# A change to a kernel

A Trainium2 kernel in raw Bass. Each change is traced through the code before it is run; then its result is given, and at the end why.

## The inputs

From the reference program:

~~~python
D_MODEL = 1024
BATCH = 1
SEQ = 2048
DEPTH = 1
MEM_LEN = 256
MLA_HEADS = 8
QK_NOPE_DIM = 64
QK_ROPE_DIM = 32
V_HEAD_DIM = 64
Q_LORA_RANK = 256
KV_LORA_RANK = 128
ROPE_THETA = 10000.0
Q_BLOCK = 128
CONV_WIDTH = 512
CONV_KSIZE = 3
XATTN_HEADS = 4
XATTN_HEAD_DIM = 128
N_GROUPS = 8
EXPERTS_PER_GROUP = 8
N_EXPERTS = N_GROUPS * EXPERTS_PER_GROUP
TOP_K_IN_GROUP = 2
EXPERT_FF = 256
DISPATCH_BLOCK = 128
N_BRANCHES = 2
EPS = 1e-6
COL_CQ = Q_LORA_RANK
COL_CKV = COL_CQ + KV_LORA_RANK
COL_KROPE = COL_CKV + QK_ROPE_DIM
COL_CONV = COL_KROPE + 3 * CONV_WIDTH
IN_COLS = COL_CONV + N_BRANCHES * D_MODEL
kernel_name = "hybrid_mla_shortconv_gated_hmoe_block"
~~~

The reference program's inputs, by name, type and shape:

~~~text
x: float32 [1, 2048, 1024]
mem: float32 [1, 256, 1024]
positions: int32 [1, 2048]
g_mix: float32 [1, 1024]
w_in: float32 [1, 1024, 4000]
b_gate: float32 [1, 2048]
g_cq: float32 [1, 256]
w_uq: float32 [1, 256, 768]
g_ckv: float32 [1, 128]
w_ukv: float32 [1, 128, 1024]
conv_w: float32 [1, 3, 512]
w_branch_a: float32 [1, 512, 1024]
w_branch_b: float32 [1, 512, 1024]
w_out: float32 [1, 1024, 1024]
g_xattn: float32 [1, 1024]
g_mem: float32 [1, 1024]
w_q_mem: float32 [1, 1024, 512]
w_kv_mem: float32 [1, 1024, 1024]
w_o_mem: float32 [1, 512, 1024]
g_moe: float32 [1, 1024]
w_router_group: float32 [1, 1024, 8]
b_router_group: float32 [1, 8]
w_router_expert: float32 [1, 1024, 64]
b_router_expert: float32 [1, 64]
w_gate_up: float32 [1, 64, 1024, 512]
w_down: float32 [1, 64, 256, 1024]
g_final: float32 [1024]
~~~

## The kernel

This version passes the check below. Parts that the changes do not touch are left out, as marked.

~~~python
import math
from contextlib import ExitStack
import numpy as np
import concourse.bass as bass
from concourse import mybir
P = 128
D = 1024
KD = D // P
T = 2048
NT = T // P
CH = 512
CM = 256
# ... lines 13 to 48 left out
    def sem(self, name):
        return self.ctx.enter_context(self.nc.semaphore(f"{self.tag}_{name}"))
# ... lines 51 to 65 left out
def norm_transpose(nc, tag, cst, src, g, hT, nt, rows_out=None, ask=None):
    R = min(4, nt)
    with ExitStack() as ctx:
        s_ = Scope(nc, ctx, tag)
# ... lines 70 to 76 left out
        x_in = [s_.sem(f"x_in{i}") for i in range(R)]
# ... lines 78 to 83 left out
        def tiles(eng, step, ahead):
# ... lines 85 to 87 left out
            if nt > R:
                with eng.Fori(0, nt // R - 1) as t:
# ... lines 90 to 97 left out
        def _(sp):
            def load(t, s):
                if not isinstance(t, int) or t > 0 or s >= R:
                    sp.wait_ge(norm_done, R * t + (s - R + 1))
                sp.dma_start(xr[:, s % R, :], src[bass.ds(P * R * t + P * s, P), :]).then_inc(x_in[s % R], 16)
# ... lines 103 to 114 left out
            if nt > R:
                with sp.Fori(0, nt // R - 1) as t:
# ... lines 117 to 125 left out
        def _(act):
            act.wait_ge(eps_set, 1)
            def squares(t, s):
                act.wait_ge(x_in[s % R], 16 * t + 16 * (s // R + 1))
# ... lines 130 to 167 left out
def front(nc, cst, vec, x, g_mix, w_slabs, pos, w_uq, w_uk, w_uv, gates_d, conv_d, qn_d, qr_d, kn_d, kr_d, v_d):
# ... lines 169 to 174 left out
    with ExitStack() as ctx:
        s_ = Scope(nc, ctx, "fr")
# ... lines 177 to 213 left out
        x_in = [s_.sem(f"x_in{i}") for i in range(4)]
# ... lines 215 to 220 left out
        w_hi, w_lo, mm_done, evac, y_done, conv_step, angle_step, pos_in, sin_done, signed = (s_.sem(n) for n in (
            "w_hi", "w_lo", "mm", "evac", "y_done", "conv_step", "angle_step", "pos_in", "sin_done", "signed"))
# ... lines 223 to 229 left out
        def x_landed(ti):
            return (x_in[ti], 16) if ti < 4 else (x_in[ti % 2], 16 * (2 + (ti - 4) // 2))
# ... lines 232 to 236 left out
        def _(sp):
            def weights(n):
                if n < N * NC_:
                    if n >= 2:
                        sp.wait_ge(w_lo, n - 1)
# ... lines 242 to 297 left out
        def _(pe):
# ... lines 299 to 304 left out
            def slab(q, n):
# ... lines 306 to 308 left out
                pe.wait_ge(w_lo, i + 1)
# ... lines 310 to 371 left out
        def _(act):
            def high(i):
                if i < N * NC_:
                    act.wait_ge(w_ready[i % 2], 16 * (i // 2 + 1))
                    if i >= 2:
                        act.wait_ge(mm_done, i - 1)
                    nc.scalar.copy(wh[:, i % 2], raw[:, i % 2]).then_inc(w_hi, 1)
# ... lines 379 to 442 left out
            high(0)
            split_out(2)
            high(1)
            split_out(3)
            for q in range(NC_):
                more = q + 1 < NC_
                for n in range(N):
                    i = N * q + n
                    if i > 0:
                        high(i + 1)
# ... lines 453 to 469 left out
        def _(dve):
            V = nc.vector
            def low(i):
                if i < N * NC_:
                    dve.wait_ge(w_hi, i + 1)
                    V.tensor_tensor(wl[:, i % 2], raw[:, i % 2], wh[:, i % 2], ALU.subtract).then_inc(w_lo, 1)
# ... lines 476 to 482 left out
            def split_out(ti):
                Q, tile = ti // TQ, slice(ti % TQ * P, (ti % TQ + 1) * P)
                for e, half in enumerate((1, 0)):
                    dve.wait_ge(out_hi, 2 * ti + e + 1)
                    f = slice(4 * half, 4 * half + 4)
                    ins = V.tensor_tensor(hl[:, Q % 2, f, tile], tp[half][:], hh[:, Q % 2, f, tile], ALU.subtract)
# ... lines 489 to 494 left out
            def angles_start(q):
# ... lines 496 to 499 left out
                link(V.tensor_scalar(ang[:], ang[:], 12582912.0, None, ALU.subtract))
# ... lines 501 to 565 left out
            low(0)
            split_out(2)
            low(1)
            split_out(3)
            for q in range(NC_):
                more = q + 1 < NC_
                for n in range(N):
                    i = N * q + n
                    if i > 0:
                        low(i + 1)
# ... lines 576 to 599 left out
def attention(nc, cst, qn_d, qr_d, kn_d, kr_d, v_d, o_d, l_d,
# ... lines 601 to 613 left out
    with ExitStack() as ctx:
        s_ = Scope(nc, ctx, "at")
# ... lines 616 to 638 left out
        names = ("raw_in", "set", "split_a", "split_p", "st", "hi", "pv", "o_out", "a_mm", "a_max", "mmin", "mhd", "mld", "m_in")
        raw_in, set_, split_a, split_p, st, hi, pv, o_out, a_mm, a_max, mmin, mhd, mld, m_in = (s_.sem(n) for n in names)
        lo = [s_.sem("lo_even"), s_.sem("lo_odd")]
# ... lines 642 to 644 left out
        def heads(eng, run):
            run(0, 0, True, False)
            with eng.Fori(0, H // 2 - 1) as t:
                run(2 * t + 1, 1, True, True)
                run(2 * t + 2, 0, True, True)
            run(H - 1, 1, False, True)
        @block.sync
        def _(sp):
# ... lines 653 to 688 left out
            with sp.Fori(0, H // 2 - 2) as t:
# ... lines 690 to 706 left out
        def _(pe):
            def scores(h, s, u, wait_max):
# ... lines 709 to 716 left out
                pe.wait_ge(hi, NU * h + u + 1)
# ... lines 718 to 724 left out
            def products(h, s, u):
                c, j = cols[u]
                off = max(0, j - 4 * c) * P
                pe.wait_ge(lo[u % 2], NU // 2 * h + u // 2 + 1 + PR // 2)
# ... lines 729 to 775 left out
        def _(act):
# ... lines 777 to 785 left out
            act.sem_inc(hi, RING)
# ... lines 787 to 793 left out
            def head(h, s, more, prev):
                for u in range(NU):
# ... lines 796 to 800 left out
                    nc.scalar.activation(ph[:, u % PR, off:CH], psS[u % RING][:, off:CH], ACT.Exp).then_inc(hi, 1)
# ... lines 802 to 815 left out
        def _(dve):
# ... lines 817 to 822 left out
            dve.sem_inc(lo[1], PR // 2)
            dve.sem_inc(a_max, 2)
            def top(h, s, v):
# ... lines 826 to 833 left out
                V.tensor_reduce(mm_[:].unsqueeze(2), nm[:], AX, ALU.min).then_inc(mmin, 1)
                dve.wait_ge(a_mm, NA * h + v + 1)
                dve.wait_ge(m_in, 32 * h + 16)
                V.tensor_copy(mh[:], psA[b][0:NT, 0:P]).then_inc(mhd, 1)
                dve.wait_ge(mhd, h + 1)
                V.tensor_tensor(ml[:], psA[b][0:NT, 0:P], mh[:], ALU.subtract).then_inc(a_max, 1)
                dve.wait_ge(a_max, NA * h + v + 3)
                dve.sem_inc(mld, 1)
            for n in range(1, PIECES, 2):
                dve.wait_ge(split_a, n + 1)
                t = slice(n % NC_ * CH, (n % NC_ + 1) * CH)
                d, x, r = ((ql, qh, qraw), (kl, kh, kraw))[n // NC_]
                V.tensor_tensor(d[:, 0, t], r[:, t], x[0:QKD, 0, t], ALU.subtract).then_inc(split_p, 1)
            for v in range(NA):
                top(0, 0, v)
            def head(h, s, more, prev):
                for u in range(NU):
                    c, j = cols[u]
                    off = max(0, j - 4 * c) * P
                    r = u % PR
                    if u % 2 == 1:
                        dve.wait_ge(hi, NU * h + u + 1 + RING)
                        V.tensor_tensor(pl[:, r, off:CH], pf[:, r, off:CH], ph[:, r, off:CH], ALU.subtract).then_inc(lo[1], 1)
                    if more:
                        for v in a_at.get(u, []):
                            top(h + 1, 1 - s, v)
                    if not more and u in (24, 26, 28, 30):
                        f = (u - 24) // 2
                        dve.wait_ge(mixer["ar_in"], 48)
                        V.reciprocal(lr[:, f, :], lr[:, f, :]).then_inc(mixer["inverted"], 1)
                    if not more and u == 32:
                        dve.wait_ge(mixer["inverted"], 4)
                        V.tensor_tensor(ar[:], ar[:], lr[:], ALU.mult).then_inc(mixer["divided"], 1)
            heads(dve, head)
        @block.gpsimd
        def _(pool):
            G_ = nc.gpsimd
            pool.sem_inc(lo[0], PR // 2)
            for s in range(2):
                G_.tensor_copy(vh[:, s, :, VD:VD + 2], cst[:, C_ONE:C_ONE + 2].unsqueeze(1).broadcast_to([P, NT, 2])).then_inc(set_, 1)
                G_.tensor_copy(vl[:, s, :, VD:VD + 2], cst[:, C_ONE + 1:C_ONE + 3].unsqueeze(1).broadcast_to([P, NT, 2])).then_inc(set_, 1)
            def split(h, s, n):
                pool.wait_ge(split_a, PIECES * h + n + 1)
                if n < PIECES - 1:
                    t = slice(n % NC_ * CH, (n % NC_ + 1) * CH)
                    d, x, r = ((ql, qh, qraw), (kl, kh, kraw))[n // NC_]
                    G_.tensor_tensor(d[:, s, t], r[:, t], x[0:QKD, s, t], ALU.subtract).then_inc(split_p, 1)
                else:
                    G_.tensor_tensor(vl[:, s, :, 0:VD], vraw[:], vh[:, s, :, 0:VD], ALU.subtract).then_inc(split_p, 1)
            for n in range(0, PIECES, 2):
                split(0, 0, n)
            def head(h, s, more, prev):
                for u in range(NU):
                    c, j = cols[u]
                    off = max(0, j - 4 * c) * P
                    r = u % PR
                    if u % 2 == 0:
                        pool.wait_ge(hi, NU * h + u + 1 + RING)
                        G_.tensor_tensor(pl[:, r, off:CH], pf[:, r, off:CH], ph[:, r, off:CH], ALU.subtract).then_inc(lo[0], 1)
                    if more and u in LO_AT:
                        split(h + 1, 1 - s, LO_AT[u])
                    if not more and u == 36:
                        pool.wait_ge(mixer["in_hi"], 1)
                        G_.tensor_tensor(aT[:, 1], ar[:], aT[:, 0], ALU.subtract).then_inc(mixer["a_lo"], 1)
            heads(pool, head)
def mix(nc, o_d, l_d, conv_d, gates_d, x, w_out, x2_d, wb_raw, wa_raw, wo_lo, ar, lr, aT, mixer):
    NM, NQ = T // CM, CM // P
    PARTS = 4 + 4 + KD
    with ExitStack() as ctx:
        s_ = Scope(nc, ctx, "mx")
        wbp, wap = (s_.sb(n, [P, 2, 4, D], F32R) for n in ("wb", "wa"))
        wop = [s_.sb("wo_hi", [P, KD, D], F32R), wo_lo]
        cv = s_.sb("cv", [P, 4, CM])
        cT = s_.sb("cT", [P, 2, 4, CM], F32R)
        gt = s_.sb("gt", [P, 4, 2, CM])
        mT = s_.sb("mT", [P, 2, KD, CM], F32R)
        m2 = s_.sb("m2", [P, 2, 2, CM])
        xr = s_.sb("xr", [P, NQ, D])
        xo = s_.sb("xo", [P, NQ, D])
        psAB = [s_.ps(f"psAB{i}", [P, CH]) for i in range(4)]
# ... lines 914 to 920 stand in the diff
        g_v = gates_d.rearrange("(a j p) t -> j p a t", a=2, p=P)
        def weight(i):
            if i < 8:
                d, r, k = (wbp, wb_raw, i) if i < 4 else (wap, wa_raw, i - 4)
                return r[:, k, :], None, d[:, 0, k, :], d[:, 1, k, :]
            k = i - 8
# ... lines 927 to 932 stand in the diff
        @block.sync
        def _(sp):
            def rows(c):
                t = bass.ts(c, CM)
                sp.dma_start(ar[:], o_d[:, t].rearrange("(f p) t -> p f t", p=P)).then_inc(ar_in, 16)
                for e in range(2):
                    sp.dma_start(lr[e * VD:(e + 1) * VD, :, :], l_d[e:H:2, t].unsqueeze(0).broadcast_to([VD, H // 2, CM])).then_inc(ar_in, 16)
            def conv(c):
                sp.dma_start(cv[:], conv_d[:, bass.ts(c, CM)].rearrange("(k p) t -> p k t", p=P)).then_inc(cv_in, 16)
            def gates(c, j):
                sp.dma_start(gt[:, j % 4, :, :], g_v[j, :, :, bass.ts(c, CM)]).then_inc(g_in[j % 4], 16)
            def xrows(c):
                sp.dma_start(xr[:], x[bass.ts(c, CM), :].rearrange("(q p) f -> p q f", p=P)).then_inc(x_in, 16)
            sp.sem_inc(stored, 16)
# ... lines 947 to 966 stand in the diff
                    sp.wait_ge(a_lo, c + 1)
                    rows(after)
                    for j in range(4):
                        sp.wait_ge(gated, 16 * c + 2 * j + 14)
                        gates(after, j)
                sp.wait_ge(o_done, 2 * NQ * c + 4 * NQ)
# ... lines 973 to 979 stand in the diff
            pe.sem_inc(o_mm, 2 * NQ)
            def branches(c, first=False):
                for j in range(KD):
# ... lines 983 to 989 stand in the diff
                        w, r = ((wbp, cT), (wap, aT))[a]
                        for i, (x_, y_) in enumerate(((0, 0), (1, 0), (0, 1))):
                            for k in range(4):
                                mm = nc.tensor.matmul(psAB[n % 4][:, 0:CM], w[:, x_, k, j * P:(j + 1) * P], r[:, y_, k, :],
                                                      start=(i == 0 and k == 0), stop=(i == 2 and k == 3))
# ... lines 995 to 1001 stand in the diff
                    for k in range(KD):
                        if n == 0:
                            pe.wait_ge(m_lo, KD * c + k + 3)
                        for i, (x_, y_) in enumerate(((0, 0), (1, 0), (0, 1))):
                            mm = nc.tensor.matmul(psO[n][:], mT[:, x_, k, q * P:(q + 1) * P], wop[y_][:, k, hf * CH:(hf + 1) * CH],
                                                  start=(k == 0 and i == 0), stop=(k == KD - 1 and i == 2))
                    mm.then_inc(o_mm, 1)
            branches(0, True)
            output(0, True)
            with pe.Fori(1, NM) as c:
                branches(c)
                output(c, False)
        @block.scalar
        def _(act):
            def high(i):
                if i < 8:
                    act.wait_ge(ab_in, 32)
                else:
                    act.wait_ge(w_in[i % 4], 16 * ((i - 8) // 4) + 16)
                stage, _src, hi, _lo = weight(i)
                nc.scalar.copy(hi, stage).then_inc(w_hi, 1)
            def conv_high(c):
                act.wait_ge(cv_in, 16 * c + 16)
                nc.scalar.copy(cT[:, 0], cv[:]).then_inc(in_hi, 1)
            def attention_high(c):
                act.wait_ge(divided, c + 1)
                nc.scalar.copy(aT[:, 0], ar[:]).then_inc(in_hi, 1)
            for i in range(4):
                high(i)
# ... lines 1031 to 1049 stand in the diff
            def conv_low(c, n):
                pool.wait_ge(in_hi, n)
                G_.tensor_tensor(cT[:, 1], cv[:], cT[:, 0], ALU.subtract).then_inc(c_lo, 1)
            def inputs(c):
                conv_low(c, 2 * c + 1)
                pool.wait_ge(in_hi, 2 * c + 2)
# ... lines 1056 to 1067 stand in the diff
                    G_.tensor_tensor(mT[:, 1, j, :], m2[:, j % 2, 0, :], mT[:, 0, j, :], ALU.subtract).then_inc(m_lo, 1)
                if more:
                    inputs(c + 1)
            chunks(pool, chunk)
        @block.vector
        def _(dve):
            V = nc.vector
            dve.sem_inc(gated, 4)
            dve.sem_inc(o_done, 2 * NQ)
            def divide(c):
                dve.wait_ge(ar_in, 48 * c + 48)
# ... lines 1079 to 1089 stand in the diff
                    for a in range(2):
                        n = 2 * j + a
                        dve.wait_ge(ab_done, 16 * c + n + 1)
# ... lines 1093 to 1098 stand in the diff
                dve.wait_ge(stored, 16 * c + 16)
                for n in range(2 * NQ):
# ... lines 1101 to 1107 stand in the diff
        ps = [s_.ps(f"ps{i}", [P, CH]) for i in range(6)]
        mm_done, taken = s_.sem("mm"), s_.sem("taken")
        block = ctx.enter_context(nc.Block())
        @block.tensor
        def _(pe):
            pe.wait_ge(w_in, 16)
            for h in range(XH):
                for k in range(KD):
                    mm = nc.tensor.matmul(ps[h][:, 0:MEM], w[:, k, h * XD:(h + 1) * XD], memT[:, k, :], start=(k == 0), stop=(k == KD - 1))
                mm.then_inc(mm_done, 1)
            for b in range(MEM // P):
                for k in range(KD):
                    mm = nc.tensor.matmul(ps[4 + b][:], memT[:, k, b * P:(b + 1) * P], w[:, k, XH * XD:], start=(k == 0), stop=(k == KD - 1))
                mm.then_inc(mm_done, 1)
        @block.vector
        def _(dve):
            for n in range(6):
                dve.wait_ge(mm_done, n + 1)
                if n < 4:
                    nc.vector.tensor_copy(kmT[:, n, :], ps[n][:, 0:MEM]).then_inc(taken, 1)
                else:
                    nc.vector.tensor_copy(vm[:, n - 4, :], ps[n][:]).then_inc(taken, 1)
def cross_attention(nc, cst, vec, kmT, vm, w_q, w_o, g_moe, w_r, b_r, lg, x2_d, x3_d, h_d):
    XS = 1.0 / math.sqrt(XD)
    NR = G + E
    TQ = CH // P
    with ExitStack() as ctx:
        s_ = Scope(nc, ctx, "xa")
        hh = s_.sb("hh", [P, KD, CH], F32R)
        hl = s_.sb("hl", [P, KD, CH], F32R)
        wqh, wql = (s_.sb(n, [P, KD, XH * XD], F32R) for n in ("wqh", "wql"))
        woh, wol = (s_.sb(n, [P, XH, D], F32R) for n in ("woh", "wol"))
        qT = s_.sb("qT", [P, 2, XH, CH])
        pr = s_.sb("pr", [P, 2, 2, MEM])
        pT = s_.sb("pT", [P, XH, 2, CH])
        oh, ol = (s_.sb(n, [P, XH, CH], F32R) for n in ("oh", "ol"))
        xa = s_.sb("xa", [P, 2, D])
        xe = s_.sb("xe", [P, 3, D])
        xn = s_.sb("xn", [P, 2, D])
        h3 = s_.sb("h3", [P, KD, P])
        sq = s_.sb("sq", [P, D], BF16)
        gb = s_.sb("gb", [P, D])
        wr = s_.sb("wr", [P, KD, NR])
        br = s_.sb("br", [P, NR])
        st = s_.sb("st", [P, 4, 3])
        eps = s_.sb("eps", [P, 1])
        nm = s_.sb("nm", [P, 8, 2])
        ls = s_.sb("ls", [P, 8, 2])
        tp = [s_.ps(f"tp{i}", [P, 4, P]) for i in range(2)]
        psQ = s_.ps("psQ", [P, CH])
        psS = [s_.ps(f"psS{i}", [P, 2, MEM]) for i in range(2)]
        psP = s_.ps("psP", [P, 2, 2, P])
        psO = [s_.ps(f"psO{i}", [P, CH]) for i in range(2)]
        a_in = [s_.sem(f"a_in{i}") for i in range(4)]
        e_in = [s_.sem(f"e_in{i}") for i in range(3)]
        x_out = [s_.sem(f"x_out{i}") for i in range(3)]
        h_out = [s_.sem(f"h_out{i}") for i in range(2)]
        wq_in, wo_in, c_in, eps_set, wq_scaled, w_hi, wq_lo, wo_lo = (s_.sem(n) for n in (
            "wq_in", "wo_in", "c_in", "eps_set", "wq_scaled", "w_hi", "wq_lo", "wo_lo"))
        sq_done, rms_done, rcp_done, a_normed, h_normed, turned, a_hi, a_lo, f_act, f_dve, l_mm, tp_free = (s_.sem(n) for n in (
            "sq_done", "rms_done", "rcp_done", "a_normed", "h_normed", "turned", "a_hi", "a_lo", "f_act", "f_dve", "l_mm", "tp_free"))
        q_mm, q_out, scored, maxed, exped, rcp, normed, p_turned, flat, o_mm, o_hi, o_lo, y_mm, added = (s_.sem(n) for n in (
            "q_mm", "q_out", "scored", "maxed", "exped", "rcp", "normed", "p_turned", "flat", "o_mm", "o_hi", "o_lo", "y_mm", "added"))
        ident = cst[:, C_ID:C_ID + P]
        wq_raw = qT[:].rearrange("p s h t -> p (s h t)").rearrange("p (k n) -> p k n", k=KD)
        wo_raw = pT[:].rearrange("p h b t -> p (h b t)").rearrange("p (k n) -> p k n", k=XH)
        order = [("a", i) for i in range(2 * TQ)]
        for c in range(NC_):
            if c + 2 < NC_:
                order += [("a", TQ * (c + 2) + i) for i in range(TQ)]
            order += [("f", TQ * c + i) for i in range(TQ)]
        at = {e: n for n, e in enumerate(order)}
        def a_tile(i):
            return xa[:, i % 2, :] if i not in (2, 3) else xe[:, i - 2, :]
        def a_landed(i):
            return (a_in[i], 16) if i < 4 else (a_in[i % 2], 16 * (2 + (i - 4) // 2))
        block = ctx.enter_context(nc.Block())
        @block.sync
        def _(sp):
            def a_rows(i):
# ... lines 1188 to 1348 left out
        def _(act):
# ... lines 1350 to 1401 left out
            nc.scalar.copy(wqh[:], wq_raw).then_inc(w_hi, 1)
# ... lines 1403 to 1405 left out
            nc.scalar.copy(woh[:], wo_raw).then_inc(w_hi, 1)
# ... lines 1407 to 1444 left out
        def _(dve):
# ... lines 1446 to 1461 left out
            def split_out(i):
                tile = slice(i % TQ * P, (i % TQ + 1) * P)
                for e, half in enumerate((1, 0)):
                    dve.wait_ge(a_hi, 2 * i + e + 1)
                    f = slice(4 * half, 4 * half + 4)
                    ins = V.tensor_tensor(hl[:, f, tile], tp[half][:], hh[:, f, tile], ALU.subtract)
# ... lines 1468 to 1494 left out
            def low_o(c, h):
                dve.wait_ge(o_hi, XH * c + h + 1)
                V.tensor_tensor(ol[:, h, :], psO[h % 2][:], oh[:, h, :], ALU.subtract).then_inc(o_lo, 1)
# ... lines 1498 to 1515 left out
            dve.wait_ge(w_hi, 1)
            V.tensor_tensor(wql[:], wq_raw, wqh[:], ALU.subtract).then_inc(wq_lo, 1)
# ... lines 1518 to 1520 left out
            dve.wait_ge(w_hi, 2)
            V.tensor_tensor(wol[:], wo_raw, woh[:], ALU.subtract).then_inc(wo_lo, 1)
# ... lines 1523 to 1571 left out
def route(nc, cst, lg, wts, tab, rows, meta, load_first_experts):
    with ExitStack() as ctx:
        s_ = Scope(nc, ctx, "rt")
# ... lines 1575 to 1629 left out
        def _(dve):
# ... lines 1631 to 1653 left out
            link(V.tensor_tensor(pg[:], gl, bc(gm[:, :, 0:1], S8), ALU.subtract))
# ... lines 1655 to 1666 left out
            link(V.tensor_tensor(gm[:, :, 2:3], gm[:, :, 2:3], gm[:, :, 1:2], ALU.subtract))
# ... lines 1668 to 1686 left out
            link(V.tensor_scalar(cnt[:, 0, :], cnt[:, 0, :], 1.0, 0.0, ALU.subtract, ALU.max))
# ... lines 1688 to 1692 left out
            link(V.tensor_tensor(cnt[:, 3, :], cnt[:, 1, :], cnt[:, 0, :], ALU.subtract))
            link(V.tensor_scalar(cnt[:, 3, :], cnt[:, 3, :], float(E - 1), float(P), ALU.add, ALU.mult))
            link(V.tensor_tensor(cnt[:, 3, :], cnt[:, 3, :], cst[:, C_E128:C_E128 + E], ALU.subtract))
# ... lines 1696 to 1729 left out
def experts(nc, cst, h_d, w_exp, y_d, tab, rows, meta, raw, r_in):
    with ExitStack() as ctx:
        s_ = Scope(nc, ctx, "ex")
# ... lines 1733 to 1749 left out
        x_in = [s_.kept("x_in0"), s_.kept("x_in1")]
        st = [s_.kept("st0"), s_.kept("st1")]
        iyd = s_.sem("iyd")
        ixd, turned, x_hi, x_lo, w_hi, w_lo, used, up, sig, gt, hid, hturn, hcopy, down, ya, yv = (s_.sem(n) for n in (
            "ixd", "turned", "x_hi", "x_lo", "w_hi", "w_lo", "used", "up", "sig", "gt", "hid", "hturn", "hcopy", "down", "ya", "yv"))
        ident = cst[:, C_ID:C_ID + P]
        block = ctx.enter_context(nc.Block())
        def overflow(eng, run):
            n_ovf = eng.value_load(meta[0:1, 32:33], min_val=0, max_val=OVF)
            with eng.If(n_ovf > 0):
                with eng.Fori(0, OVF) as o:
                    with eng.If(o < n_ovf):
                        run(o + E)
        def steps(eng, step):
            for j in range(1, RAW + 1):
                step(j, 0, j, True)
            with eng.Fori(1, E // RAW - 1) as t:
# ... lines 1767 to 1773 left out
        def _(sp):
            def load(e, r, i):
                sp.dma_start(raw[:, r, i, :], w_exp[bass.ds(e, 1), i].rearrange("a p n -> p (a n)")).then_inc(r_in[r][i], 16)
            with sp.Fori(0, E // RAW - 1) as t:
                for r in range(RAW):
                    e = RAW * t + r
                    for i in range(2):
                        sp.wait_ge(w_lo, 2 * e + i + 1)
# ... lines 1782 to 1791 left out
        def _(pool):
            def gather(b, s, first=False):
                if not first:
# ... lines 1795 to 1798 left out
                nc.gpsimd.indirect_dma_start(xg[:, s, :], None, h_d, bass.IndirectOffsetOnAxis(ap=ix[:, s:s + 1].bitcast(U32), axis=0),
                                             bounds_check=T - 1, oob_is_err=False).then_inc(x_in[s], 16)
# ... lines 1801 to 1813 left out
            with pool.Fori(2, E // 2) as t:
# ... lines 1815 to 1825 left out
        def _(pe):
            def turn(b, s, nx, first=False):
                pe.wait_ge(x_in[s], nx)
                if not first:
# ... lines 1830 to 1833 left out
            def gate_up(b, s, free=None):
                if free is not None:
                    pe.wait_ge(hid, free + 1)
                for i in range(2):
                    pe.wait_ge(x_lo, 2 * b + i + 1)
                    pe.wait_ge(w_lo, 2 * b + i + 1)
# ... lines 1840 to 1880 left out
        def _(act):
            def weights_high(e, s, r, nw, free=None):
                for i in range(2):
# ... lines 1884 to 1886 left out
                    nc.scalar.copy(gh[:, s, i], raw[:, r, i, :].rearrange("p (k n) -> p k n", k=KD // 2)).then_inc(w_hi, 1)
            def take_x(b, s, first=False):
                act.wait_ge(turned, b + 1)
                for i in range(2):
                    if not first:
# ... lines 1892 to 1936 left out
        def _(dve):
            V = nc.vector
            def weights_low(e, s, r):
                for i in range(2):
                    dve.wait_ge(w_hi, 2 * e + i + 1)
                    V.tensor_tensor(gl[:, s, i], raw[:, r, i, :].rearrange("p (k n) -> p k n", k=KD // 2), gh[:, s, i], ALU.subtract).then_inc(w_lo, 1)
            def take_x(b, s):
                for i in range(2):
                    dve.wait_ge(x_hi, 2 * b + i + 1)
                    V.tensor_tensor(xl[:, s, 4 * i:4 * i + 4, :], psX[i][:], xh[:, s, 4 * i:4 * i + 4, :], ALU.subtract).then_inc(x_lo, 1)
# ... lines 1947 to 1979 left out
def combine(nc, x3_d, y_d, wts, g, out):
    R = 4
    with ExitStack() as ctx:
        s_ = Scope(nc, ctx, "cb")
# ... lines 1984 to 1990 left out
        x_in = [s_.sem(f"x_in{i}") for i in range(R)]
# ... lines 1992 to 1998 left out
        def _(sp):
            def load(i, s):
                sp.dma_start(xr[:, s, :], x3_d[bass.ts(i, P), :]).then_inc(x_in[s], 16)
# ... lines 2002 to 2010 left out
            with sp.Fori(0, NT // R - 1) as t:
# ... lines 2012 to 2018 left out
        def tiles(eng, add, norm):
            add(0, 0)
            with eng.Fori(0, NT // R - 1) as t:
# ... lines 2022 to 2029 left out
        def _(dve):
# ... lines 2031 to 2033 left out
            def add(t, s):
                i, r, n = R * t + s, s % R, 16 * t + 16 * (s // R + 1)
                dve.wait_ge(x_in[r], n)
# ... lines 2037 to 2049 left out
        def _(act):
            act.wait_ge(eps_set, 1)
            with act.Fori(0, NT // R) as t:
# ... lines 2053 to 2179 left out
~~~

## The check

Each version is built for the chip and then run in the instruction-level simulator with its race detector on. The run must end, and the outputs must be finite and agree with the reference within bounds. A version can fail by a data race, a semaphore race, a deadlock, NaN or inf, wrong values, a read of memory that it has not written, or a refusal by the build. The simulator fills memory that was never written with NaN and refuses most reads of bytes that still belong to an earlier tile.

## Change 1, to the kernel above

~~~diff
--- before.py
+++ after.py
@@ -914,7 +914,7 @@
         psO = [s_.ps(f"psO{i}", [P, CH]) for i in range(2 * NQ)]
         w_in = [s_.sem(f"w_in{i}") for i in range(4)]
         g_in = [s_.sem(f"g_in{i}") for i in range(4)]
-        w_hi, w_lo_v, w_lo_p, cv_in, x_in = (s_.sem(n) for n in ("w_hi", "w_lo_v", "w_lo_p", "cv_in", "x_in"))
+        w_hi, w_lo, cv_in, x_in = (s_.sem(n) for n in ("w_hi", "w_lo", "cv_in", "x_in"))
         ab_in, ar_in, inverted, divided, in_hi, a_lo = (mixer[n] for n in ("ab_in", "ar_in", "inverted", "divided", "in_hi", "a_lo"))
         c_lo, ab_done, gated, mixed, m_hi, m_lo, o_mm, o_done, stored = (s_.sem(n) for n in (
             "c_lo", "ab_done", "gated", "mixed", "m_hi", "m_lo", "o_mm", "o_done", "stored"))
@@ -927,6 +927,11 @@
             return (xr, xo)[i // 2 % 2][:, i % 2, :], w_out[k * P:(k + 1) * P, :], wop[0][:, k, :], wop[1][:, k, :]
         def chunks(eng, run):
             with eng.Fori(0, NM - 1) as c:
+                run(c, True)
+            run(NM - 1, False)
+        def chunks_first(eng, run):
+            run(0, True, True)
+            with eng.Fori(1, NM - 1) as c:
                 run(c, True)
             run(NM - 1, False)
         block = ctx.enter_context(nc.Block())
@@ -947,20 +952,21 @@
             conv(0)
             for i in range(8, PARTS):
                 if i >= 12:
-                    sp.wait_ge(w_lo_p, i - 11)
+                    sp.wait_ge(w_lo, i - 3)
                 stage, src, _hi, _lo = weight(i)
                 sp.dma_start(stage, src).then_inc(w_in[i % 4], 16)
                 if i == 9:
                     for j in range(4):
                         gates(0, j)
-            sp.wait_ge(w_lo_p, PARTS - 8)
-            xrows(0)
-            def chunk(c, more):
-                here = sp.snap(c + 0) if more else c
-                after = sp.snap(c + 1) if more else None
+            def chunk(c, more, first=False):
+                here = sp.snap(c + 0) if more and not first else c
+                after = sp.snap(c + 1) if more and not first else c + 1
                 for j in range(4):
                     sp.wait_ge(gated, 16 * c + 2 * j + 6)
                     gates(here, j + 4)
+                if first:
+                    sp.wait_ge(w_lo, PARTS)
+                    xrows(0)
                 if more:
                     sp.wait_ge(c_lo, c + 1)
                     conv(after)
@@ -973,7 +979,7 @@
                 sp.dma_start(x2_d[bass.ts(here, CM), :].rearrange("(q p) f -> p q f", p=P), xo[:]).then_inc(stored, 16)
                 if more:
                     xrows(after)
-            chunks(sp, chunk)
+            chunks_first(sp, chunk)
             sp.wait_ge(stored, 16 * NM + 16)
         @block.tensor
         def _(pe):
@@ -983,7 +989,7 @@
                     for a in range(2):
                         n = 2 * j + a
                         if first and j == 0:
-                            pe.wait_ge(w_lo_v, 4 * a + 4)
+                            pe.wait_ge(w_lo, 4 * a + 4)
                         if j == 0:
                             pe.wait_ge((c_lo, a_lo)[a], c + 1)
                         pe.wait_ge(gated, 16 * c + n + 1)
@@ -995,7 +1001,7 @@
                         mm.then_inc(ab_done, 1)
             def output(c, first):
                 if first:
-                    pe.wait_ge(w_lo_p, PARTS - 8)
+                    pe.wait_ge(w_lo, PARTS)
                 for n in range(2 * NQ):
                     q, hf = n // 2, n % 2
                     pe.wait_ge(o_done, 2 * NQ * c + n + 1)
@@ -1031,19 +1037,21 @@
             conv_high(0)
             for i in range(4, 8):
                 high(i)
-            for i in range(8, PARTS):
+            for i in range(8, 12):
                 high(i)
-            def chunk(c, more):
+            def chunk(c, more, first=False):
                 for j in range(KD):
                     act.wait_ge(mixed, KD * c + j + 1)
                     if j == 0:
                         act.wait_ge(o_mm, 2 * NQ * c + 2 * NQ)
                     nc.scalar.copy(mT[:, 0, j, :], m2[:, j % 2, 0, :]).then_inc(m_hi, 1)
+                    if first and 2 <= j < 6:
+                        high(10 + j)
                 if more:
                     act.wait_ge(ab_done, 16 * c + 16)
                     conv_high(c + 1)
                     attention_high(c + 1)
-            chunks(act, chunk)
+            chunks_first(act, chunk)
         @block.gpsimd
         def _(pool):
             G_ = nc.gpsimd
@@ -1056,12 +1064,6 @@
                 G_.tensor_tensor(aT[:, 1], ar[:], aT[:, 0], ALU.subtract).then_inc(a_lo, 1)
             pool.sem_inc(m_lo, 2)
             conv_low(0, 2)
-            for i in range(8, PARTS):
-                if i == 8:
-                    pool.wait_ge(w_lo_v, 8)
-                pool.wait_ge(w_hi, i + 1)
-                stage, _src, hi, lo = weight(i)
-                G_.tensor_tensor(lo, stage, hi, ALU.subtract).then_inc(w_lo_p, 1)
             def chunk(c, more):
                 for j in range(KD):
                     pool.wait_ge(m_hi, KD * c + j + 1)
@@ -1079,11 +1081,15 @@
                 V.reciprocal(lr[:], lr[:]).then_inc(inverted, 1)
                 dve.wait_ge(inverted, c + 4)
                 V.tensor_tensor(ar[:], ar[:], lr[:], ALU.mult).then_inc(divided, 1)
-            for i in range(8):
+            def low(i):
                 dve.wait_ge(w_hi, i + 1)
                 stage, _src, hi, lo = weight(i)
-                V.tensor_tensor(lo, stage, hi, ALU.subtract).then_inc(w_lo_v, 1)
-            def chunk(c, more):
+                if i == 8:
+                    dve.wait_ge(w_lo, 8)
+                V.tensor_tensor(lo, stage, hi, ALU.subtract).then_inc(w_lo, 1)
+            for i in range(8):
+                low(i)
+            def chunk(c, more, first=False):
                 for j in range(KD):
                     dve.wait_ge(g_in[j % 4], 32 * c + 16 * (j // 4) + 16)
                     dve.wait_ge(m_lo, KD * c + j + 1)
@@ -1093,6 +1099,8 @@
                         V.tensor_tensor(m2[:, j % 2, a, :], psAB[n % 4][:, 0:CM], gt[:, j % 4, 1 - a, :], ALU.mult).then_inc(gated, 1)
                     dve.wait_ge(gated, 16 * c + 2 * j + 6)
                     V.tensor_tensor(m2[:, j % 2, 0, :], m2[:, j % 2, 0, :], m2[:, j % 2, 1, :], ALU.add).then_inc(mixed, 1)
+                    if first:
+                        low(8 + j)
                 if more:
                     divide(c + 1)
                 dve.wait_ge(x_in, 16 * c + 16)
@@ -1101,7 +1109,7 @@
                     q, hf = n // 2, slice(n % 2 * CH, n % 2 * CH + CH)
                     dve.wait_ge(o_mm, 2 * NQ * c + n + 1 + 2 * NQ)
                     V.tensor_tensor(xo[:, q, hf], psO[n][:], xr[:, q, hf], ALU.add).then_inc(o_done, 1)
-            chunks(dve, chunk)
+            chunks_first(dve, chunk)
 def mem_keys_values(nc, memT, w, w_in, kmT, vm):
     with ExitStack() as ctx:
         s_ = Scope(nc, ctx, "mk")
~~~

### Trace

1. Hunks in order.
- Semaphores: `w_lo_v` and `w_lo_p` become one `w_lo`.
- `chunks_first`: trip 0 peeled with `first=True`, then `Fori(1, NM - 1)`, then `NM - 1`.
- SP: restage wait becomes `w_lo >= i - 3`; `xrows(0)` moves into chunk 0 behind `w_lo >= PARTS`; `here`/`after` depend on `first`.
- PE: `branches` and `output` wait on `w_lo`.
- ACT: `high(8..11)` stay in front; `high(12..15)` move into chunk 0 at j = 2..5.
- Pool: its eight subtracts and their waits go.
- DVE: `low(i)` for 0..7 in front, `low(8 + j)` after each j of chunk 0.
- Buffers: `xr`, `xo` (stages), `wop[0]`, `wop[1]` (`wo_lo`). No shape or PSUM bank changes.

2. Constants. `PARTS = 4 + 4 + KD` = 16, NM = 8, NQ = 2. Stages from `(xr, xo)[i // 2 % 2][:, i % 2, :]`: i = 8, 9 give xr[0], xr[1]; 10, 11 give xo[0], xo[1]; 12, 13 give xr again; 14, 15 give xo again. Each slot is used twice, four apart.

3. Who increments `w_lo`? Only `V.tensor_tensor(lo, stage, hi, ALU.subtract).then_inc(w_lo, 1)` on DVE, with i rising from 0 to 15. A value n therefore means lows 0..n-1 are complete, the DVE queue being strict FIFO. Merging the two counters introduces no second producer, so no wait can be met by the wrong increment. The old Pool count `i - 11` meant low(i-4) done; with eight lows ahead, that is `i - 3`. For i = 12: 9, which is low(8). For i = 15: 12, low(11).

4. Can a restage overwrite a stage still being read? Load 12 overwrites xr[0]. Its readers are ACT `high(8)` and DVE `low(8)`. `low` waits `dve.wait_ge(w_hi, i + 1)`, so `w_lo >= 9` covers both. The same holds for 13..15. Each `w_in[i % 4]` receives its second 16 only after its first was consumed: load 12 follows low(8), which follows high(8), which waited `w_in[0] >= 16`. `high(12)` asks for 16*((12-8)//4)+16 = 32. No shared in-flight count.

5. Does SP, now stuck at load 12 until DVE is inside chunk 0, starve DVE? DVE j = 0 needs `g_in[0] >= 16`; `gates(0, j)` for j = 0..3 is issued at i == 9, ahead of the stall. It needs `m_lo >= 1` (Pool adds 2 at the start), `ab_done >= 1`, which PE gives after `w_lo >= 4`, then `w_lo >= 8` for a = 1; lows 0..7 precede the chunk. `low(8)` needs `w_hi >= 9`; ACT runs 8..11 before its chunk. ACT's `conv_high(0)` waits for `conv(0)`, which SP issues before the loop. So `w_lo` reaches 9 after j = 0.

6. j = 1, 2, 3 on DVE: lows 9, 10, 11, all with `w_hi` available up to 12. They use gates 1..3, already sent. m_lo at j = 2 must be 3: Pool's first low, from ACT's copy of j = 0, which waits `o_mm >= 4`, supplied by `pe.sem_inc(o_mm, 2 * NQ)`. At j = 3, m_lo 4 needs ACT's copy of j = 1, ahead of every inserted `high`. Thus `w_lo` reaches 12 and all four late loads leave SP.

7. j = 4: DVE needs gate 4, `g_in[0] >= 32`. SP then issues it on `gated >= 6` (4 initial plus 2). m_lo 5 needs ACT's copy of j = 2, which precedes `high(12)`. `low(12)` needs `w_hi >= 13`: `high(12)` follows copy j = 2 and load 12, which needs only low(8). Closed.

8. j = 5..7: m_lo 6 needs ACT copy 3, queued behind high(12); m_lo 7 needs copy 4, behind high(13); m_lo 8 needs copy 5, behind high(14). Those need loads 12, 13, 14, released by lows 8, 9, 10. `low(15)` needs high(15), after copy 5 and load 15, released by low(11). None points to a later DVE item. Gates 5, 6, 7 wait on gated 8, 10, 12, meaning j = 1..3. No cycle.

9. SP then waits `w_lo >= 16`, placed after gates 4..7, so DVE can reach low(15). Does `xrows(0)` collide with stages 12, 13 in xr? Those lows are done, and their highs before them. DVE reads xr only after `x_in >= 16`. `conv(1)` and `rows(1)` follow this wait; DVE's `divide(1)` and ACT's `conv_high(1)` come after low(15) in their own queues, so they merely wait. `ar` is reloaded behind `a_lo >= 1` as before.

10. Could DVE's first `xo` write race with the stage read by low(14), low(15)? DVE waits `o_mm >= 5`; PE's real output starts only after `pe.wait_ge(w_lo, PARTS)`. That also covers ACT's reads of xo and orders all `wo_hi`, `wo_lo` writes before the matmuls read them.

11. `wo_lo` is handed in from outside, beside `wb_raw` and `wa_raw`. If it shares their bytes, low(8) must follow lows 0..7 reading them. `if i == 8: dve.wait_ge(w_lo, 8)` keeps what Pool's `pool.wait_ge(w_lo_v, 8)` gave, and ACT's reads are covered through `w_hi`. The Trainium skill warns, on the VectorE page, that program order does not by itself make a same-engine read-after-write safe there; for this overwrite after reads, the explicit wait gives the order. The allocation is left out. PE's branch matmuls read `wbp`, `wap`, `cT`, `aT`; the old Pool writes to `wo_lo` had no wait tying them to the end of those reads either, so the layout question rests on unseen lines.

12. Removed Pool waits: nothing later in Pool's chunk reads stages or `wo` buffers; `mT[:, 1]` depends on `m_hi`. Pool keeps `chunks`, indexing 0..6 in the loop; its counts depend only on c, so a different loop split is harmless.

13. Loop edges. Peeled c = 0: `here` = 0, `after` = 1, plain ints valid for `bass.ts`. Loop c = 1..6: both are snapped. Final c = 7: `after` = 8 is computed but used only under `more`. Middle trip c = 3: the waits are unchanged and `first` is False. End: `stored >= 144` = 16 initial plus eight stores. All chunks run once.

14. Legality of the moved subtract: two SBUF inputs starting at partition 0 and an SBUF F32R output, the form DVE already used for lows 0..7. ACT's added copies repeat an existing form. The old names `w_lo_v`, `w_lo_p` disappear from every printed line in `mix`; no stray use is visible. There is one semaphore fewer.

15. m2 reuse: `low` touches no m2 byte; m2's double slots stay guarded by `m_lo >= 8c + j + 1` and by `gated`.

16. Weighing: every traced wait has an earlier producer, and every reused stage has a covering wait. The riskiest new access is the late restage of xr and then `xrows(0)` over it, closed by `sp.wait_ge(w_lo, PARTS)`. Remaining doubt lies in the unseen allocation of `wo_lo`. The forecast is that the version passes.

Verdict before the run: it passes the check (chance of passing: 92 in 100).

### Result

The version passed the check. It also gave the right result on a Trainium2 chip.

## Why change 1 passed

A near version deadlocked:

~~~text
DeadlockException: Deadlock detected!
simulate(): machine quiescent with 47 timeline(s) still parked — deadlock:
  core 0 I-10796: parked on SemWait { wait: SyncWait { sync_type: semaphore, id: 179, ant_name: Some("mx_w_lo"), wait_mode: sem_ge_imm, wait_value: Some(16), wait_reg: None }, receive_overhead_ns: 0 }
  core 0 I-11074: parked on SemWait { wait: SyncWait { sync_type: semaphore, id: 184, ant_name: Some("mx_gated"), wait_mode: sem_ge_imm, wait_value: Some(13), wait_reg: None }, receive_overhead_ns: 29 }
~~~

From that version to this one:

~~~diff
--- before.py
+++ after.py
@@ -959,12 +959,13 @@
                     for j in range(4):
                         gates(0, j)
-            sp.wait_ge(w_lo, PARTS)
-            xrows(0)
-            def chunk(c, more):
-                here = sp.snap(c + 0) if more else c
-                after = sp.snap(c + 1) if more else None
+            def chunk(c, more, first=False):
+                here = sp.snap(c + 0) if more and not first else c
+                after = sp.snap(c + 1) if more and not first else c + 1
                 for j in range(4):
                     sp.wait_ge(gated, 16 * c + 2 * j + 6)
                     gates(here, j + 4)
+                if first:
+                    sp.wait_ge(w_lo, PARTS)
+                    xrows(0)
                 if more:
                     sp.wait_ge(c_lo, c + 1)
@@ -979,5 +980,5 @@
                 if more:
                     xrows(after)
-            chunks(sp, chunk)
+            chunks_first(sp, chunk)
             sp.wait_ge(stored, 16 * NM + 16)
         @block.tensor
~~~

The change makes DVE produce `low(8)` to `low(15)` inside chunk 0, one after each j. It could most easily break at SP, whose `sp.wait_ge(w_lo, PARTS)` needs all sixteen lows while SP also supplies the gates that DVE needs to get there.

DVE at j = 4 waits `g_in[0]` for 32, which only `gates(0, 4)` brings. In this version SP first runs its four `gates(here, j + 4)`, released by `gated` at 6, 8, 10 and 12, which j = 0..3 reach. Only then does it wait for 16 and issue `xrows(0)`.

The near version put that wait ahead of the chunk loop. DVE finishes j = 0..3, so `w_lo` stops at 8 + 4 = 12 and `gated` at 4 + 8 = 12. The message fits: one timeline parked on `mx_w_lo` for 16, another on `mx_gated` for 13, which is PE's wait at n = 12 in chunk 0. The engines are not named. As PE is at the `gated` wait, the `w_lo` waiter is SP by the code.

The rule comes from the code: a queue must not wait for a count whose producer needs something later in that queue. The pass and the chip result stand for this version; no chip run of the near version is shown.

The trace in hindsight. The forecast was right. Steps 7 to 9 decided it: gates 4..7 precede SP's wait for 16, so DVE can reach `low(15)`.

Step 9 is false in "ACT's `conv_high(1)` come after low(15) in their own queues": `low(15)` is on DVE only. ACT's queue holds `high(15)`, and `conv_high(1)` follows that and `ab_done` at 16. No hazard results. The other counts hold on recount, the `stored` total of 144 (16 plus eight stores of 16) included.

Step 11 rested on the left-out allocation of `wo_lo`; the pass settles that doubt for the check, and the chip's result was right too.

To carry over. When work moves from a prologue into a loop's first trip, check each wait for its full count: anything the producer still needs from the waiting queue must stand before that wait.
